# A change to a kernel

A Trainium2 kernel in Tile for eight cores. Each change is traced through the code before it is run; then its result is given, and at the end why.

## The inputs

From the reference program:

~~~python
D_MODEL = 1024
BATCH = 1
SEQ = 2048
DEPTH = 2
HEAD_DIM = 64
Q_HEADS = 8
KV_HEADS = 2
GROUP = Q_HEADS // KV_HEADS
ATTN_WIDTH = Q_HEADS * HEAD_DIM
KV_WIDTH = KV_HEADS * HEAD_DIM
WINDOW = 128
BLOCK = 128
POOL_WIDTH = D_MODEL - ATTN_WIDTH
POOL_WINDOWS = (2, 4, 8, 16)
POOL_GROUPS = len(POOL_WINDOWS)
POOL_GC = POOL_WIDTH // POOL_GROUPS
EVEN_IN = ATTN_WIDTH + 2 * KV_WIDTH + ATTN_WIDTH + POOL_WIDTH + POOL_WIDTH
EVEN_MIX = ATTN_WIDTH + POOL_WIDTH
CONV_WIDTH = D_MODEL
CONV_K = 31
ODD_IN = 3 * CONV_WIDTH
EPS = 1e-6
NEG = -1e30
N_EVEN = (DEPTH + 1) // 2
N_ODD = DEPTH // 2
kernel_name = "hybrid_swa_pool_conformer_sandwich"
_drawn_inputs = setup_float32
def setup_float32(seed: int = 0) -> dict:
    key = jax.random.key(0)
    ks = jax.random.split(key, 16)
    f32 = jnp.float32
    nrm = lambda k, shape, s: jax.random.normal(k, shape, f32) * s
    return {
        'x': nrm(ks[0], (BATCH, SEQ, D_MODEL), 1.0),
        'pre_norm': 1.0 + nrm(ks[1], (DEPTH, D_MODEL), 0.05),
        'post_norm': 1.0 + nrm(ks[2], (DEPTH, D_MODEL), 0.05),
        'a_w_in': nrm(ks[3], (N_EVEN, D_MODEL, EVEN_IN), D_MODEL ** -0.5),
        'a_sinks': nrm(ks[4], (N_EVEN, Q_HEADS), 0.5),
        'b_pool_w': nrm(ks[5], (N_EVEN, POOL_GROUPS, POOL_GC, POOL_GC), POOL_GC ** -0.5),
        'b_pool_scale': 1.0 + nrm(ks[6], (N_EVEN, POOL_WIDTH), 0.1),
        'ab_w_out': nrm(ks[7], (N_EVEN, EVEN_MIX, D_MODEL), EVEN_MIX ** -0.5),
        'c_w_in': nrm(ks[8], (N_ODD, D_MODEL, ODD_IN), D_MODEL ** -0.5),
        'c_dw_w': nrm(ks[9], (N_ODD, CONV_K, 1, CONV_WIDTH), CONV_K ** -0.5),
        'c_dw_b': nrm(ks[10], (N_ODD, CONV_WIDTH), 0.02),
        'c_ln_g': 1.0 + nrm(ks[11], (N_ODD, CONV_WIDTH), 0.05),
        'c_ln_b': nrm(ks[12], (N_ODD, CONV_WIDTH), 0.02),
        'c_w_out': nrm(ks[13], (N_ODD, CONV_WIDTH, D_MODEL), CONV_WIDTH ** -0.5),
    }
def setup_float32(seed=0):
    import zlib
    import numpy as np
    out = dict(_drawn_inputs(seed))
    spreads = {}
    factors = {'a_sinks': 4.598, 'c_ln_b': 4.863}
    for name, (base, spread) in spreads.items():
        noise = np.random.default_rng([zlib.crc32(name.encode()), seed]).standard_normal(out[name].shape)
        drawn = base * np.exp(spread * noise) if base else spread * noise
        out[name] = __import__('jax').numpy.asarray(drawn.astype(out[name].dtype))
    for name, factor in factors.items():
        out[name] = (out[name] * factor).astype(out[name].dtype)
    return out
def setup_inputs():
    return {k: jnp.asarray(v).astype(jnp.bfloat16) for k, v in setup_float32(0).items()}
~~~

## The kernel

This version passes the check below.

~~~python
import numpy as np
import ml_dtypes
import concourse.bass as bass
import concourse.tile as tile
from concourse import mybir
from concourse.libnrt import PhysicalAddress, logical_to_physical_core_id
from concourse.replica_groups import get_dma_mask_from_physical
BF = mybir.dt.bfloat16
F32 = mybir.dt.float32
AF = mybir.ActivationFunctionType
ALU = mybir.AluOpType
AX = mybir.AxisListType
D = 1024
EPS = 1e-6
NEG = -1e30
GROUPS = [list(range(8))]
def input_shard_spec():
    return {}
def _tables():
    bf = ml_dtypes.bfloat16
    ident = np.eye(128, dtype=np.float32)
    q = np.arange(128)[:, None]
    j = np.arange(128)[None, :]
    prev = (j > q)
    dist = np.where(prev, 128 + q - j, q - j).astype(np.float32)
    slopes = 2.0 ** (-8.0 * np.arange(1, 9) / 8)
    bias = np.stack([-s * dist for s in slopes], axis=1).reshape(128, 1024)
    lt = (q <= j).astype(np.float32)
    m32 = np.tile(np.eye(32, dtype=np.float32), (4, 1))
    ca = np.concatenate([ident, m32], axis=1)
    cb = np.concatenate([bias, np.tile(lt, (1, 4)), prev.astype(np.float32) * NEG], axis=1)
    pm = np.tile(prev, (1, 4)).astype(np.int16)
    percore = np.zeros((8, 128, 66), np.float32)
    for c in range(8):
        percore[c, :, 0] = 1.0 if c > 0 else 0.0
        percore[c, :, 1] = 0.0 if c > 0 else 1.0
        for g, w in enumerate((2, 4, 8, 16)):
            for t in range(16):
                cnt = min(w, t + 1) if c == 0 else w
                percore[c, :, 2 + g * 16 + t] = w / cnt
    return ca.astype(bf), cb.astype(bf), pm, percore
def kernel(tc, ins, outs):
    nc = tc.nc
    V, S, G, T = nc.vector, nc.scalar, nc.gpsimd, nc.tensor
    out = outs[0]
    ca_np, cb_np, pm_np, pc_np = _tables()
    ca_d = nc.inline_tensor(ca_np, "k_ca")
    cb_d = nc.inline_tensor(cb_np, "k_cb")
    pm_d = nc.inline_tensor(pm_np, "k_pm")
    pc_d = nc.inline_tensor(pc_np, "k_pc")
    NCB = cb_np.shape[1]
    x = ins["x"]
    pid = nc.partition_id()
    pidv = V.partition_id()
    from contextlib import ExitStack
    with ExitStack() as es:
        wp = es.enter_context(tc.sbuf_pool(name="wp", bufs=1))
        ps = es.enter_context(tc.psum_pool(name="ps", bufs=8))
        wk = es.enter_context(tc.sbuf_pool(name="wk", bufs=2))
        dp = es.enter_context(tc.tile_pool(name="dp", bufs=1, space=bass.MemoryType.DRAM))
        s0 = ExitStack()
        l0 = s0.enter_context(tc.sbuf_pool(name="l0", bufs=1))
        def bank(shape, dt=F32):
            return ps.tile(shape, dt, name="bank", tag="bank")
        wA = l0.tile([128, 8, 2304], BF, name="wA")
        wO = l0.tile([128, 8, D], BF, name="wO")
        xs = wp.tile([128, 3, D], BF, name="xs")
        ca = wp.tile([128, ca_np.shape[1]], BF, name="ca")
        nc.scalar.dma_start(out=ca[:], in_=ca_d[:, :])
        ident, m32 = ca[:, 0:128], ca[:, 128:160]
        rowsA = l0.tile([16, 128], BF, name="rowsA")
        nc.scalar.dma_start(out=rowsA[:], in_=ins["pre_norm"].rearrange("l (n p) -> (l n) p", p=128))
        for t in (2, 1):
            nc.sync.dma_start(out=xs[:, t, :], in_=x[0, bass.ds(pid * 256 + (t - 1) * 128, 128), :])
        nc.sync.dma_start(out=xs[:, 0, :], in_=x[0, bass.ds(((pid + 7) % 8) * 256 + 128, 128), :])
        aw = ins["a_w_in"][0].rearrange("(k p) n -> p k n", p=128)
        pc = wp.tile([128, 66], F32, name="pc")
        nc.sync.dma_start(out=pc[:], in_=pc_d[bass.ds(pid, 1), :, :].rearrange("o p f -> p (o f)"))
        nc.sync.dma_start(out=wA[:, :, 512:768], in_=aw[:, :, 512:768])
        dww = wp.tile([31, D], BF, name="dww")
        nc.sync.dma_start(out=dww[:], in_=ins["c_dw_w"][0, :, 0, :])
        nc.sync.dma_start(out=wA[:, :, 0:512], in_=aw[:, :, 0:512])
        cb = l0.tile([128, NCB], BF, name="cb")
        nc.sync.dma_start(out=cb[:], in_=cb_d[:, :])
        bias = cb[:, 0:1024].rearrange("p (h j) -> p h j", h=8)
        ltm = cb[:, 1024:1536]
        negp = cb[:, 1536:1664]
        pmk = l0.tile([128, 512], mybir.dt.int16, name="pmk")
        nc.sync.dma_start(out=pmk[:], in_=pm_d[:, :])
        sink = wp.tile([128, 8], BF, name="sink")
        nc.sync.dma_start(out=sink[:], in_=ins["a_sinks"][0:1, :].partition_broadcast(128))
        rowsB = l0.tile([28, 128], BF, name="rowsB")
        r0 = 0
        for src, n in ((ins["b_pool_scale"][0, :], 4), (ins["c_dw_b"][0, :], 8),
                       (ins["c_ln_g"][0, :], 8), (ins["c_ln_b"][0, :], 8)):
            nc.sync.dma_start(out=rowsB[r0:r0 + n, :], in_=src.rearrange("(n p) -> n p", p=128))
            r0 += n
        for lo, hi in ((1280, 1792), (1792, 2304), (768, 1280)):
            nc.sync.dma_start(out=wA[:, :, lo:hi], in_=aw[:, :, lo:hi])
        pw = l0.tile([128, 4, 128], BF, name="pw")
        nc.sync.dma_start(out=pw[:], in_=ins["b_pool_w"][0].rearrange("g c d -> c g d"))
        ow = ins["ab_w_out"][0]
        nc.sync.dma_start(out=wO[:, 4:8, :], in_=ow[512:1024, :].rearrange("(k p) n -> p k n", p=128))
        nc.sync.dma_start(out=wO[0:64, 0:4, :], in_=ow[0:256, :].rearrange("(k p) n -> p k n", p=64))
        nc.sync.dma_start(out=wO[64:128, 0:4, :], in_=ow[256:512, :].rearrange("(k p) n -> p k n", p=64))
        pgs = wp.tile([128, 2, D], BF, name="pgs")
        for l in range(2):
            nc.sync.dma_start(out=pgs[:, l, :], in_=ins["post_norm"][l:l + 1, :].partition_broadcast(128))
        wab = wp.tile([128, 8, 2048], BF, name="wab")
        wg = wp.tile([128, 8, 1024], BF, name="wg")
        cw = ins["c_w_in"][0].rearrange("(k p) n -> p k n", p=128)
        for lo in (1024, 0, 1536, 512):
            nc.sync.dma_start(out=wab[:, :, lo:lo + 512], in_=cw[:, :, lo:lo + 512])
        nc.sync.dma_start(out=wg[:], in_=cw[:, :, 2048:3072])
        junk = wp.tile([128, D], BF, name="junk")
        ones = wp.tile([128, 1], BF, name="ones")
        V.memset(ones[:], 1.0 / D)
        onesf = wp.tile([128, 128], F32, name="onesf")
        V.memset(onesf[:], 1.0)
        dum = wp.tile([128, 1], F32, name="dum")
        onesb = wp.tile([128, 128], BF, name="onesb")
        V.memset(onesb[:], 1.0)
        wT = l0.tile([128, 8, 32], BF, name="wT")
        V.memset(wT[:], 0.0)
        nhalf = wp.tile([128, 4], F32, name="nhalf")
        G.memset(nhalf[:], -0.5)
        def rstd_of(r, ss, more=0.0):
            G.tensor_scalar(r, ss, more, EPS, ALU.add, ALU.add)
            G.tensor_tensor(r, r, nhalf[:, 0:1], ALU.pow)
        ms = es.enter_context(tc.manual_schedule(engines={mybir.EngineType.PE, mybir.EngineType.Activation,
                                                          mybir.EngineType.DVE, mybir.EngineType.Pool}))
        S.activation(dum[:], onesf[:, 0:1], AF.Exp)
        warm = bank([128, 128])
        def warm_up(n):
            for _ in range(n):
                T.matmul(warm[:], onesb[:], onesb[:], start=True, stop=True)
        warm_up(36)
        vpa = bank([128, 16], BF)
        T.transpose(vpa[:], rowsA[:], ident[0:16, 0:16])
        pre = wp.tile([128, 16], F32, name="pre")
        g0, g1 = pre[:, 0:8], pre[:, 8:16]
        def to_features(xn, gvec, dst, c0):
            tp = bank([128, 8, 128], BF)
            for k in range(8):
                T.transpose(tp[:, k, :], xn[:, k * 128:(k + 1) * 128], ident)
            for k, m in ((0, 2), (2, 5)):
                V.tensor_tensor(dst[:, k:m, c0:c0 + 128], tp[:, k:m], gvec[:, k:m].unsqueeze(2).broadcast_to([128, m - k, 128]), ALU.mult)
            for k in range(5, 8):
                S.activation(dst[:, k, c0:c0 + 128], tp[:, k], AF.Copy, scale=gvec[:, k:k + 1])
        hT = l0.tile([128, 8, 384], BF, name="hT")
        ss0 = wp.tile([128, 4], F32, name="ss0")
        rs0 = wp.tile([128, 3], F32, name="rs0")
        S.activation(junk[:, 0:512], xs[:, 2, 0:512], AF.Square, scale=1.0 / 32, accum_out=ss0[:, 2:3])
        pooled = l0.tile([128, 4, 256], BF, name="pooled")
        V.tensor_tensor_reduce(pooled[:, 2:4].rearrange("p g s -> p (g s)"), xs[:, 2, 512:1024], xs[:, 2, 512:1024], 1.0 / D, 0.0, ALU.mult, ALU.add, ss0[:, 3:4])
        S.activation(junk[:], xs[:, 1, :], AF.Square, scale=1.0 / 32, accum_out=ss0[:, 1:2])
        S.activation(junk[:], xs[:, 0, :], AF.Square, scale=1.0 / 32, accum_out=ss0[:, 0:1])
        for t in (2, 1, 0):
            rstd_of(rs0[:, t:t + 1], ss0[:, t:t + 1], ss0[:, 3:4] if t == 2 else 0.0)
            if t == 0:
                G.tensor_tensor(rs0[:, 0:1], rs0[:, 0:1], pc[:, 0:1], ALU.mult)
        def normed(t):
            xn = wk.tile([128, D], BF, name="xn", tag="xn%d" % t, bufs=1)
            V.tensor_scalar(xn[:], xs[:, t, :], rs0[:, t:t + 1], None, ALU.mult)
            return xn
        xnB = normed(2)
        V.tensor_copy(pre[:], vpa[:])
        xnA = normed(1)
        warm_up(8)
        to_features(xnB, g0, hT, 256)
        warm_up(8)
        to_features(xnA, g0, hT, 128)
        KORD = (0, 1, 5, 2, 3, 4, 6, 7)
        def proj(ps_ap, w, rhs, c0, n):
            for k in KORD:
                T.matmul(ps_ap, w(k), rhs[:, k, c0:c0 + n], start=(k == 0), stop=(k == 7))
        def wcols(w, lo):
            return lambda k: w[:, k, lo:lo + 128]
        def proj_heads(ps_ap, lo, g, c0=128, n=256):
            for k in range(8):
                for b in range(2):
                    c = lo + 256 * b + 64 * g
                    T.matmul(ps_ap[64 * b:64 * b + 64], wA[:, k, c:c + 64], hT[:, k, c0:c0 + n],
                             start=(k == 0), stop=(k == 7))
        vs = l0.tile([128, 3, 128], BF, name="vs")
        vp = bank([128, 3, 128])
        def vproj(t):
            for k in range(8):
                T.matmul(vp[:, t], hT[:, k, t * 128:(t + 1) * 128], wA[:, k, 640:768], start=(k == 0), stop=(k == 7))
        vproj(2)
        vproj(1)
        to_features(normed(0), g0, hT, 0)
        cW = wp.tile([128, 32, 8, 32], BF, name="cW")
        wv = l0.tile([128, 8, 4, 8], BF, name="wv")
        def build_cw(ct):
            G.tensor_tensor(cW[:, ct * 4:ct * 4 + 4].rearrange("p g i c -> p (g i) c"),
                            m32.unsqueeze(1).broadcast_to([128, 32, 32]),
                            wv[:, ct].rearrange("p g i -> p (g i)").unsqueeze(2).broadcast_to([128, 32, 32]), ALU.mult)
        wtp = bank([128, 8, 32], BF)
        for ct in range(8):
            T.transpose(wtp[:, ct, 0:31], dww[:, ct * 128:(ct + 1) * 128], ident[0:31, 0:31])
        V.tensor_scalar(wT[:, :, 0:31], wtp[:, :, 0:31], 0.5, None, ALU.mult)
        nsink = wp.tile([128, 8], F32, name="nsink")
        V.tensor_scalar(nsink[:], sink[:], -1.0, None, ALU.mult)
        bias0 = l0.tile([128, 8, 128], BF, name="bias0")
        V.scalar_tensor_tensor(bias0[:], negp.unsqueeze(1).broadcast_to([128, 8, 128]), pc[:, 1:2],
                               bias, ALU.mult, ALU.add)
        qT = l0.tile([128, 4, 256], BF, name="qT")
        kT = l0.tile([128, 384], BF, name="kT")
        for gp in range(2):
            qp = bank([128, 2, 256])
            for e in range(2):
                proj_heads(qp[:, e], 0, 2 * gp + e)
            if gp == 0:
                S.mul(qT[:, 0:2], qp[:], 0.125)
                wvp = bank([128, 4, 8, 8])
                for gq in range(4):
                    for j in range(4):
                        T.matmul(wvp[32 * j:32 * j + 32, gq], ident[:, 32 * gq:32 * gq + 32], wT[:, :, 8 * j:8 * j + 8],
                                 start=True, stop=True)
                V.tensor_copy(wv[:], wvp[:].rearrange("p g c i -> p c g i"))
                for ct in range(3):
                    build_cw(ct)
            else:
                V.tensor_scalar(qT[:, 2:4], qp[:], 0.125, None, ALU.mult)
        kp = bank([128, 384])
        proj(kp[:], wcols(wA, 512), hT, 0, 384)
        S.copy(kT[:], kp[:])
        vproj(0)
        V.tensor_copy(vs[:], vp[:])
        vd = l0.tile([128, 2, 128], BF, name="vd")
        G.tensor_tensor(vd[:], vs[:, 1:3], vs[:, 0:2], ALU.subtract)
        vpb = bank([128, 28], BF)
        T.transpose(vpb[:], rowsB[:], ident[0:28, 0:28])
        vec = wp.tile([128, 28], F32, name="vec")
        V.tensor_copy(vec[:], vpb[:])
        psc, dwb, lng, lnb = vec[:, 0:4], vec[:, 4:12], vec[:, 12:20], vec[:, 20:28]
        def score_mm(qb, kvs=(0, 1)):
            bk = {kv: [bank([128, 4, 128]), bank([128, 4, 128])] for kv in kvs}
            for g in range(4):
                for n in range(2):
                    for kv in kvs:
                        r = slice(64 * kv, 64 * kv + 64)
                        c0 = 128 + qb * 128 - 128 * n
                        T.matmul(bk[kv][n][:, g], qT[r, g, qb * 128:qb * 128 + 128], kT[r, c0:c0 + 128], start=True, stop=True)
            return bk
        Ps = [l0.tile([128, 8, 128], BF, name="P%d" % i) for i in range(2)]
        def sm_max(qb, kv, bk):
            cur, prv = bk[kv]
            mrg = wk.tile([128, 4, 128], F32, name="mrg", tag="ptmp0")
            V.copy_predicated(cur[:], pmk[:].rearrange("p (g j) -> p g j", g=4), prv[:])
            nm = wk.tile([128, 4], F32, name="nm", tag="nm")
            for g in range(4):
                h = 4 * kv + g
                V.tensor_tensor_reduce(mrg[:, g], cur[:, g], bias0[:, h] if qb == 0 else bias[:, h], -1.0,
                                       nsink[:, h:h + 1], ALU.add, ALU.min, nm[:, g:g + 1])
            es_ = wk.tile([128, 4], F32, name="es", tag="es")
            V.tensor_tensor(es_[:], nm[:], nsink[:, 4 * kv:4 * kv + 4], ALU.subtract)
            return mrg, nm, es_
        def sm_exp(qb, kv, st_):
            mrg, nm, es_ = st_
            sm = wk.tile([128, 4], F32, name="sm", tag="sm")
            for g in range(4):
                S.activation(Ps[qb][:, 4 * kv + g], mrg[:, g], AF.Exp, scale=-1.0, bias=nm[:, g:g + 1], accum_out=sm[:, g:g + 1])
            S.activation(es_[:], es_[:], AF.Exp)
            return sm
        def sm_norm(qb, kv, st_, sm):
            es_ = st_[2]
            P = Ps[qb][:, 4 * kv:4 * kv + 4]
            V.tensor_tensor(sm[:], sm[:], es_[:], ALU.add)
            V.reciprocal(sm[:], sm[:])
            for g in range(4):
                V.tensor_scalar(P[:, g], P[:, g], sm[:, g:g + 1], None, ALU.mult)
        us = l0.tile([128, 4, 272], F32, name="us")
        sga = l0.tile([128, 4, 256], BF, name="sga")
        sgb = l0.tile([128, 4, 256], BF, name="sgb")
        mixT = l0.tile([128, 8, 256], BF, name="mixT")
        def u_mm(g):
            up = bank([128, 272])
            proj(up[:], wcols(wA, 1280 + 128 * g), hT, 112, 272)
            return up
        psum = l0.tile([128, 4, 272], F32, name="psum")
        def pool_sum(g):
            cur, w = us[:, g], 1
            for step in range(g + 1):
                nx = psum[:, g] if step == g else wk.tile([128, 272], F32, name="pl", tag="pl%d" % (step % 2), bufs=1)
                lo = 2 * w - 1
                G.tensor_tensor(nx[:, lo:272], cur[:, lo:272], cur[:, lo - w:272 - w], ALU.add)
                cur, w = nx, 2 * w
            G.tensor_tensor(cur[:, 16:32], cur[:, 16:32], pc[:, 2 + 16 * g:18 + 16 * g], ALU.mult)
        def pool_fin(g):
            V.scalar_tensor_tensor(pooled[:, g], psum[:, g, 16:272], 1.0 / (2 << g), us[:, g, 16:272], ALU.mult, ALU.subtract)
        def gate_pair(lo, i):
            gp = bank([128, 2, 256])
            for e in range(2):
                proj(gp[:, e], wcols(wA, lo + 128 * (2 * i + e)), hT, 128, 256)
            return gp
        def ga_tile(t):
            gp = bank([128, 4, 128])
            for g in range(4):
                proj_heads(gp[:, g], 768, g, 128 + 128 * t, 128)
            return gp
        def ga_ev(gp, t):
            S.activation(sga[:, :, 128 * t:128 * t + 128], gp[:], AF.Silu)
        def gate_ev(gp, dst, i):
            S.activation(dst[:, 2 * i:2 * i + 2], gp[:], AF.Silu)
        def att_tr(qb, kv):
            tp = bank([128, 4, 128], BF)
            for g in range(4):
                T.transpose(tp[:, g], Ps[qb][:, 4 * kv + g], ident)
            pa_ = wk.tile([128, 512], BF, name="pta", tag="pta")
            S.copy(pa_[:], tp[:].rearrange("p g j -> p (g j)"))
            pc_ = wk.tile([128, 512], BF, name="ptc", tag="ptc")
            V.tensor_tensor(pc_[:], pa_[:], ltm, ALU.mult)
            return pa_, pc_
        def att_pv(qb, pts):
            ya = bank([128, 4, 128])
            for n, w in ((0, vs[:, qb]), (1, vd[:, qb])):
                for kv in range(2):
                    yr = ya[64 * kv:64 * kv + 64].rearrange("p g j -> p (g j)")
                    T.matmul(yr, w[:, 64 * kv:64 * kv + 64], pts[kv][n][:], start=(n == 0), stop=(n == 1))
            return ya
        def att_mix(qb, ya):
            V.tensor_tensor(mixT[:, 0:4, qb * 128:(qb + 1) * 128], ya[:], sga[:, :, qb * 128:(qb + 1) * 128], ALU.mult)
        def out_part(yp, lhs, t, w, ks, first, last, n0=0):
            for n in range(n0, n0 + len(yp)):
                for k in ks:
                    T.matmul(yp[n - n0][:], lhs[:, k, t * 128:(t + 1) * 128], w[:, k, n * 512:(n + 1) * 512],
                             start=(first and k == ks[0]), stop=(last and k == ks[-1]))
        def banks2():
            return [bank([128, 512]), bank([128, 512])]
        def post(l, yp, resid, dst, act=False):
            sq = wk.tile([128, 4], F32, name="sq", tag="sq")
            tmp = []
            for n, p in enumerate(yp):
                w = p[:].shape[-1]
                c = sum(q[:].shape[-1] for q in yp[:n])
                S.activation(junk[:, 0:w], p[:], AF.Square, scale=1.0 / 32, accum_out=sq[:, n:n + 1])
                tm = wk.tile([128, 512], F32, name="ptmp", tag="ptmp%d" % (n % 2))[:, 0:w]
                V.tensor_tensor(tm, p[:], pgs[:, l, c:c + w], ALU.mult)
                tmp.append((tm, c, w))
                if act and n + 2 == len(yp):
                    G.tensor_scalar(sq[:, 3:4], sq[:, 0:1], EPS, None, ALU.add)
                    G.tensor_tensor(sq[:, 3:4], sq[:, 3:4], sq[:, 1:2], ALU.add)
                if n == 0:
                    yield
            if act:
                S.activation(sq[:, 3:4], sq[:, len(yp) - 1:len(yp)], AF.Sqrt, bias=sq[:, 3:4])
                V.reciprocal(sq[:, 3:4], sq[:, 3:4])
            else:
                rstd_of(sq[:, 3:4], sq[:, 0:1], sq[:, 1:2])
            yield
            if act:
                tm, c, w = tmp.pop()
                S.activation(tm, tm, AF.Copy, scale=sq[:, 3:4])
                G.tensor_tensor(dst[:, c:c + w], tm, resid[:, c:c + w], ALU.add)
            for tm, c, w in tmp:
                V.scalar_tensor_tensor(dst[:, c:c + w], tm, sq[:, 3:4], resid[:, c:c + w], ALU.mult, ALU.add)
        x1 = wp.tile([128, 2, D], F32, name="x1")
        h1T = wp.tile([128, 8, 256], BF, name="h1T")
        ss1 = wp.tile([128, 2, 4], F32, name="ss1")
        def boundary(t, yp):
            yield from post(0, yp, xs[:, t + 1], x1[:, t])
            q = ss1[:, t]
            for n in range(2):
                S.activation(junk[:, 0:512], x1[:, t, n * 512:(n + 1) * 512], AF.Square, scale=1.0 / 32,
                             accum_out=q[:, n:n + 1])
            rstd_of(q[:, 3:4], q[:, 0:1], q[:, 1:2])
            yield
            xn = wk.tile([128, D], BF, name="xn", tag="xn%d" % t, bufs=1)
            V.tensor_scalar(xn[:, 0:512], x1[:, t, 0:512], q[:, 3:4], None, ALU.mult)
            S.activation(xn[:, 512:1024], x1[:, t, 512:1024], AF.Copy, scale=q[:, 3:4])
            yield
            to_features(xn, g1, h1T, t * 128)
        LO, HI = (0, 1, 2, 3), (4, 5, 6, 7)
        b1 = score_mm(1)
        up = [u_mm(0), u_mm(1)]
        b0 = score_mm(0, (0,))
        s10 = sm_max(1, 0, b1)
        S.copy(us[:, 0], up[0][:])
        e10 = sm_exp(1, 0, s10)
        S.copy(us[:, 1], up[1][:])
        s11 = sm_max(1, 1, b1)
        pool_sum(0)
        pool_sum(1)
        up = [u_mm(2), u_mm(3)]
        e11 = sm_exp(1, 1, s11)
        sm_norm(1, 0, s10, e10)
        S.copy(us[:, 2], up[0][:])
        S.copy(us[:, 3], up[1][:])
        pool_sum(2)
        pool_sum(3)
        for ct in range(3, 8):
            build_cw(ct)
        s00 = sm_max(0, 0, b0)
        e00 = sm_exp(0, 0, s00)
        b0 = score_mm(0, (1,))
        sm_norm(1, 1, s11, e11)
        s01 = sm_max(0, 1, b0)
        gb0 = gate_pair(1792, 0)
        t1 = [att_tr(1, 0), att_tr(1, 1)]
        e01 = sm_exp(0, 1, s01)
        S.activation(dum[:], onesf[:, 0:1], AF.Silu)
        pool_fin(0)
        pool_fin(1)
        pool_fin(2)
        gb1 = gate_pair(1792, 1)
        gate_ev(gb0, sgb, 0)
        gate_ev(gb1, sgb, 1)
        sm_norm(0, 0, s00, e00)
        gaB = ga_tile(1)
        ga_ev(gaB, 1)
        ya1 = att_pv(1, t1)
        pool_fin(3)
        yp = [bank([128, 2, 256]), bank([128, 2, 256])]
        for g in range(4):
            T.matmul(yp[g // 2][:, g % 2], pw[:, g], pooled[:, g], start=True, stop=True)
        for g in range(4):
            V.scalar_tensor_tensor(mixT[:, 4 + g], yp[g // 2][:, g % 2], psc[:, g:g + 1], sgb[:, g], ALU.mult, ALU.mult)
        att_mix(1, ya1)
        sm_norm(0, 1, s01, e01)
        ypB = banks2()
        out_part(ypB, mixT, 1, wO, HI, True, False)
        t0 = [att_tr(0, 0), att_tr(0, 1)]
        out_part(ypB, mixT, 1, wO, LO, False, True)
        gaA = ga_tile(0)
        bB = boundary(1, ypB)
        next(bB)
        next(bB)
        ga_ev(gaA, 0)
        ya0 = att_pv(0, t0)
        ypA = banks2()
        out_part(ypA, mixT, 0, wO, HI, True, False)
        next(bB)
        att_mix(0, ya0)
        next(bB)
        out_part(ypA[0:1], mixT, 0, wO, LO, False, True)
        for _ in bB:
            pass
        out_part(ypA[1:2], mixT, 0, wO, LO, False, True, 1)
        bA = boundary(0, ypA)
        s0.close()
        l1 = es.enter_context(tc.sbuf_pool(name="l1", bufs=1, reuse_waits="tile"))
        wD = l1.tile([128, 8, D], BF, name="wD")
        nc.sync.dma_start(out=wD[:], in_=ins["c_w_out"][0].rearrange("(k p) n -> p k n", p=128))
        glu = l1.tile([128, 8, 264], BF, name="glu")
        G.memset(glu[:, :, 256:264], 0.0)
        def ab(ct, c0, n):
            bk = bank([128, 2, n])
            proj(bk[:, 0], wcols(wab, 1024 + 128 * ct), h1T, c0, n)
            proj(bk[:, 1], wcols(wab, 128 * ct), h1T, c0, n)
            th = wk.tile([128, n], BF, name="th", tag="th")
            S.activation(th[:], bk[:, 0], AF.Tanh, scale=0.5)
            V.scalar_tensor_tensor(glu[:, ct, c0:c0 + n], th[:], 1.0, bk[:, 1], ALU.add, ALU.mult)
        snd = l1.tile([128, 8, 32], BF, name="snd")
        rcv = l1.tile([128, 8, 8, 32], BF, name="rcv")
        gd = dp.tile([D, 264], BF, name="gd")
        G4 = l1.tile([128, 32, 288], BF, name="G4")
        gdr = gd[:].rearrange("(t g c) s -> c t g s", t=4, g=8)
        def bounce(cp):
            (G if cp == 2 else S).dma_start(out=gd[cp * 256:(cp + 1) * 256, :].rearrange("(t p) s -> p t s", p=128),
                        in_=glu[:, 2 * cp:2 * cp + 2, :])
            for j in range(4):
                nc.sync.dma_start(out=G4[32 * j:32 * j + 32, cp * 8:cp * 8 + 8, 30 - 8 * j:287 - 8 * j],
                                  in_=gdr[:, cp, :, 0:257])
        next(bA)
        next(bA)
        ab(0, 128, 128)
        next(bA)
        with tc.collective(replica_groups=GROUPS, shared_outs=[rcv[:]], sems=1) as cc:
            ab(1, 128, 128)
            ab(2, 128, 128)
            next(bA)
            for ct in range(3, 7):
                ab(ct, 128, 128)
            for _ in bA:
                pass
            ab(7, 128, 128)
            V.tensor_copy(snd[:], glu[:, :, 224:256])
            inc = cc.remote_dma_broadcast_einops(rcv[:].rearrange("p r c s -> p r (c s)"), snd[:].rearrange("p c s -> p (c s)"),
                                                 remote_sem=cc.sems[0], repeat="R p f -> S p R f")
            for ct in range(4):
                ab(ct, 0, 128)
                if ct % 2:
                    bounce(ct // 2)
            cc.wait_inc(cc.sems[0], inc, acquire=[rcv[:]])
        hal = l1.tile([128, 8, 32], BF, name="hal")
        V.tensor_scalar(hal[:], rcv[:, bass.ds((pidv + 7) % 8, 1)].rearrange("p o c s -> p (o c) s"), pc[:, 0:1], None, ALU.mult)
        G4h = G4[:].rearrange("p (t q) s -> p t q s", q=4)
        def halo(gq):
            for j in range(4):
                V.tensor_copy(G4h[32 * j:32 * j + 32, :, gq, 0:30 - 8 * j], hal[32 * gq:32 * gq + 32, :, 8 * j + 2:32])
        halo(0)
        ab(4, 0, 128)
        halo(1)
        ab(5, 0, 128)
        bounce(2)
        halo(2)
        ab(6, 0, 128)
        halo(3)
        ab(7, 0, 128)
        bounce(3)
        evs = [l1.tile([128, 8, D], BF, name="evA")[:],
               wab[:, 0:4, :].rearrange("p k n -> p (k n)").rearrange("p (r f) -> p r f", r=8)]
        cc = es.enter_context(tc.collective(replica_groups=GROUPS, shared_outs=evs, sems=14))
        sg = l1.tile([128, 8, 256], BF, name="sg")
        def gate(h, t, es_=range(4), gp=None):
            gp = gp or bank([128, 4, 128])
            for e in es_:
                proj(gp[:, e], wcols(wg, 128 * (4 * h + e)), h1T, 128 * t, 128)
            return gp
        def gate_out(gp, h, t):
            S.activation(sg[:, 4 * h:4 * h + 4, 128 * t:128 * t + 128], gp[:], AF.Silu)
        cf = l1.tile([128, 8, 256], BF, name="cf")
        csq = l1.tile([128, 8, 256], BF, name="csq")
        def conv(ct):
            cp = bank([128, 256])
            for i in range(8):
                for gq in range(4):
                    T.matmul(cp[32 * gq:32 * gq + 32, :], cW[:, ct * 4 + gq, i, :], G4[:, ct * 4 + gq, i:i + 256],
                             start=(i == 0), stop=(i == 7))
            V.tensor_scalar(cf[:, ct], cp[:], dwb[:, ct:ct + 1], None, ALU.add)
            S.activation(csq[:, ct], cp[:], AF.Square, bias=dwb[:, ct:ct + 1])
        def stats(ct):
            for t in range(2):
                for n, src in enumerate((cf, csq)):
                    T.matmul(st[:, 2 * t + n:2 * t + n + 1], src[:, ct, t * 128:(t + 1) * 128], ones[:],
                             start=(ct == 0 and t == 0 and n == 0), stop=(ct == 7 and t == 1 and n == 1))
        g01 = gate(0, 1, (0, 1))
        for ct in range(8):
            conv(ct)
        st = bank([128, 4])
        for ct in range(7):
            stats(ct)
        gate(0, 1, (2, 3), g01)
        gate_out(g01, 0, 1)
        stats(7)
        g11 = gate(1, 1)
        gate_out(g11, 1, 1)
        stv = st[:].rearrange("p (t n) -> p n t", n=2)
        mu = wp.tile([128, 2], F32, name="mu")
        V.tensor_copy(mu[:], stv[:, 0])
        var = wp.tile([128, 2], F32, name="var")
        V.tensor_tensor(var[:], mu[:], mu[:], ALU.mult)
        V.tensor_tensor(var[:], stv[:, 1], var[:], ALU.subtract)
        V.tensor_scalar(var[:], var[:], 0.0, EPS, ALU.max, ALU.add)
        rl = wp.tile([128, 2], F32, name="rl")
        for t in (1, 0):
            G.tensor_tensor(rl[:, t:t + 1], var[:, t:t + 1], nhalf[:, 0:1], ALU.pow)
        nmr = wp.tile([128, 2], F32, name="nmr")
        RB = l1.tile([128, 2, 256], BF, name="RB")
        rbp = bank([128, 2, 256])
        def rb_dg(t):
            dgs = []
            for n, src in enumerate((rl, nmr)):
                if n == 1:
                    V.scalar_tensor_tensor(nmr[:, t:t + 1], mu[:, t:t + 1], -1.0, rl[:, t:t + 1], ALU.mult, ALU.mult)
                dg = wk.tile([128, 128], BF, name="dg", tag="dg")
                V.tensor_scalar(dg[:], ident, src[:, t:t + 1], None, ALU.mult)
                dgs.append(dg)
            return dgs
        def rb_mm(t, dgs):
            for n in range(2):
                T.matmul(rbp[:, n, t * 128:(t + 1) * 128], onesb[:], dgs[n][:], start=True, stop=True)
        def rb_copy(t):
            V.tensor_copy(RB[:, :, t * 128:(t + 1) * 128], rbp[:, :, t * 128:(t + 1) * 128])
        rb_mm(1, rb_dg(1))
        rb_copy(1)
        yT = l1.tile([128, 8, 256], BF, name="yT")
        obs = [l1.tile([128, D], BF, name="ob%d" % t) for t in range(2)]
        orr = out[0].rearrange("(r t p) d -> p t r d", t=2, p=128)
        RG = tuple((r,) for r in range(1, 8))
        def send(t, sems):
            for arm in tc.SwitchCoreId([mybir.EngineType.Pool], n=256):
                me = arm.logical % 8
                def phys(r):
                    return logical_to_physical_core_id(arm.logical - me + r, arm.node_id_4)
                def mask(r):
                    return get_dma_mask_from_physical(phys(r), phys(0))
                if me == 0:
                    cc.wait_entry_barrier(synchronizes=[evs[t]])
                    for sem, rs in zip(sems, RG):
                        cc.wait_inc(sem, sum(bin(mask(r)).count("1") for r in rs),
                                    acquire=[evs[t][:, rs[0]:rs[-1] + 1]])
                else:
                    dst = PhysicalAddress.from_phys(phys(0), node_id=arm.node_id_4)
                    sem = next(sm for sm, rs in zip(sems, RG) if me in rs)
                    cc.remote_dma(evs[t][:, me], obs[t][:], remote_sem=sem, pid=dst.pnc, routing_id=dst.rid,
                                  dma_engine_mask=mask(me))
        zs = {}
        def z_of(t, h, es_=(0, 4)):
            c = slice(128 * t, 128 * t + 128)
            if (t, h) not in zs:
                zs[t, h] = wk.tile([128, 512], BF, name="z", tag=("pta", "ptc")[h])[:].rearrange("p (c s) -> p c s", c=4)
            z = zs[t, h][:, es_[0]:es_[1]]
            q, n = slice(4 * h + es_[0], 4 * h + es_[1]), es_[1] - es_[0]
            V.tensor_tensor(z, cf[:, q, c], RB[:, 0:1, c].broadcast_to([128, n, 128]), ALU.mult)
            V.tensor_tensor(z, z, RB[:, 1:2, c].broadcast_to([128, n, 128]), ALU.add)
        def z_silu(t, h):
            for e in range(4):
                ct = 4 * h + e
                S.activation(zs[t, h][:, e], zs[t, h][:, e], AF.Silu, bias=lnb[:, ct:ct + 1], scale=lng[:, ct:ct + 1])
        def y_mul(t, h, e, n):
            c, q = slice(128 * t, 128 * t + 128), slice(4 * h + e, 4 * h + e + n)
            V.tensor_tensor(yT[:, q, c], zs[t, h][:, e:e + n], sg[:, q, c], ALU.mult)
        z_of(1, 0, (0, 2))
        z_of(1, 0, (2, 4))
        z_silu(1, 0)
        z_of(1, 1, (0, 2))
        y_mul(1, 0, 0, 2)
        z_of(1, 1, (2, 4))
        z_silu(1, 1)
        g00 = gate(0, 0)
        gate_out(g00, 0, 0)
        ypB = banks2()
        def outB(n, ct):
            T.matmul(ypB[n][:], yT[:, ct, 128:256], wD[:, ct, n * 512:(n + 1) * 512], start=(ct == 0), stop=(ct == 7))
        for ct in range(2):
            for n in range(2):
                outB(n, ct)
        dg0 = rb_dg(0)
        rb_mm(0, dg0)
        y_mul(1, 0, 2, 2)
        for ct in range(2, 4):
            for n in range(2):
                outB(n, ct)
        y_mul(1, 1, 0, 2)
        rb_copy(0)
        z_of(0, 0, (0, 2))
        y_mul(1, 1, 2, 2)
        z_of(0, 0, (2, 4))
        z_silu(0, 0)
        z_of(0, 1)
        for n in range(2):
            for ct in range(4, 8):
                outB(n, ct)
        g10 = gate(1, 0)
        pB = post(1, ypB, x1[:, 1], obs[1])
        next(pB)
        y_mul(0, 0, 0, 4)
        next(pB)
        z_silu(0, 1)
        gate_out(g10, 1, 0)
        for _ in pB:
            pass
        y_mul(0, 1, 0, 4)
        S.activation(dum[:], onesf[:, 0:1], AF.Sqrt)
        ypA = [bank([128, 512]), bank([128, 256]), bank([128, 256])]
        for ks in (LO, HI):
            for p, c, w in ((ypA[0], 0, 512), (ypA[1], 512, 256), (ypA[2], 768, 256)):
                for k in ks:
                    T.matmul(p[:], yT[:, k, 0:128], wD[:, k, c:c + w], start=(k == 0), stop=(k == 7))
        send(1, cc.sems[0:7])
        for _ in post(1, ypA, x1[:, 0], obs[0], True):
            pass
        send(0, cc.sems[7:14])
        with tc.If(pid == 0):
            for t in (1, 0):
                nc.sync.dma_start(out=orr[:, t, 0], in_=obs[t][:])
                for r in (1, 2, 4, 5, 6, 3, 7):
                    nc.sync.dma_start(out=orr[:, t, r], in_=evs[t][:, r])
~~~

## The check

Each version is built for the chip and then run in the instruction-level simulator with its race detector on. The run must end, and the outputs must be finite and agree with the reference within bounds. A version can fail by a data race, a semaphore race, a deadlock, NaN or inf, wrong values, a read of memory that it has not written, or a refusal by the build. The simulator fills memory that was never written with NaN and refuses most reads of bytes that still belong to an earlier tile. Tile gives a tile its slot at its first write; tiles of one tag take their slots in the order in which the code first writes them, while other ready work may be reordered; a deadlock over slots is found when the kernel is built.

## Change 1, to the kernel above

~~~diff
--- before.py
+++ after.py
@@ -113,7 +113,7 @@
             nc.sync.dma_start(out=wab[:, :, lo:lo + 512], in_=cw[:, :, lo:lo + 512])
         nc.sync.dma_start(out=wg[:], in_=cw[:, :, 2048:3072])
         junk = wp.tile([128, D], BF, name="junk")
-        ones = wp.tile([128, 1], BF, name="ones")
+        ones = wp.tile([128, 128], BF, name="ones")
         V.memset(ones[:], 1.0 / D)
         onesf = wp.tile([128, 128], F32, name="onesf")
         V.memset(onesf[:], 1.0)
@@ -511,8 +511,9 @@
             return gp
         def gate_out(gp, h, t):
             S.activation(sg[:, 4 * h:4 * h + 4, 128 * t:128 * t + 128], gp[:], AF.Silu)
-        cf = l1.tile([128, 8, 256], BF, name="cf")
-        csq = l1.tile([128, 8, 256], BF, name="csq")
+        cs = l1.tile([128, 8, 2, 256], BF, name="cs")
+        cf, csq = cs[:, :, 0], cs[:, :, 1]
+        acc = l1.tile([128, 2, 512], BF, name="acc")
         def conv(ct):
             cp = bank([128, 256])
             for i in range(8):
@@ -520,52 +521,38 @@
                     T.matmul(cp[32 * gq:32 * gq + 32, :], cW[:, ct * 4 + gq, i, :], G4[:, ct * 4 + gq, i:i + 256],
                              start=(i == 0), stop=(i == 7))
             V.tensor_scalar(cf[:, ct], cp[:], dwb[:, ct:ct + 1], None, ALU.add)
-            S.activation(csq[:, ct], cp[:], AF.Square, bias=dwb[:, ct:ct + 1])
-        def stats(ct):
-            for t in range(2):
-                for n, src in enumerate((cf, csq)):
-                    T.matmul(st[:, 2 * t + n:2 * t + n + 1], src[:, ct, t * 128:(t + 1) * 128], ones[:],
-                             start=(ct == 0 and t == 0 and n == 0), stop=(ct == 7 and t == 1 and n == 1))
+            if ct == 7:
+                V.tensor_tensor(csq[:, ct], cf[:, ct], cf[:, ct], ALU.mult)
+            else:
+                S.activation(csq[:, ct], cp[:], AF.Square, bias=dwb[:, ct:ct + 1])
+        def csv(ct):
+            return cs[:, ct].rearrange("p n s -> p (n s)")
         g01 = gate(0, 1, (0, 1))
         for ct in range(8):
             conv(ct)
-        st = bank([128, 4])
-        for ct in range(7):
-            stats(ct)
+            if ct == 2:
+                V.tensor_tensor(acc[:, 0], csv(0), csv(1), ALU.add)
+            if ct == 4:
+                V.tensor_tensor(acc[:, 1], csv(2), csv(3), ALU.add)
+                V.tensor_tensor(acc[:, 0], acc[:, 0], acc[:, 1], ALU.add)
+            if ct == 6:
+                V.tensor_tensor(acc[:, 1], csv(4), csv(5), ALU.add)
+        st = bank([128, 2, 256])
+        for n, src in enumerate((acc[:, 0], acc[:, 1], csv(6), csv(7))):
+            T.matmul(st[:].rearrange("p n s -> p (n s)"), ones[:], src, start=(n == 0), stop=(n == 3))
         gate(0, 1, (2, 3), g01)
         gate_out(g01, 0, 1)
-        stats(7)
         g11 = gate(1, 1)
-        gate_out(g11, 1, 1)
-        stv = st[:].rearrange("p (t n) -> p n t", n=2)
-        mu = wp.tile([128, 2], F32, name="mu")
-        V.tensor_copy(mu[:], stv[:, 0])
-        var = wp.tile([128, 2], F32, name="var")
-        V.tensor_tensor(var[:], mu[:], mu[:], ALU.mult)
-        V.tensor_tensor(var[:], stv[:, 1], var[:], ALU.subtract)
-        V.tensor_scalar(var[:], var[:], 0.0, EPS, ALU.max, ALU.add)
-        rl = wp.tile([128, 2], F32, name="rl")
-        for t in (1, 0):
-            G.tensor_tensor(rl[:, t:t + 1], var[:, t:t + 1], nhalf[:, 0:1], ALU.pow)
-        nmr = wp.tile([128, 2], F32, name="nmr")
-        RB = l1.tile([128, 2, 256], BF, name="RB")
-        rbp = bank([128, 2, 256])
-        def rb_dg(t):
-            dgs = []
-            for n, src in enumerate((rl, nmr)):
-                if n == 1:
-                    V.scalar_tensor_tensor(nmr[:, t:t + 1], mu[:, t:t + 1], -1.0, rl[:, t:t + 1], ALU.mult, ALU.mult)
-                dg = wk.tile([128, 128], BF, name="dg", tag="dg")
-                V.tensor_scalar(dg[:], ident, src[:, t:t + 1], None, ALU.mult)
-                dgs.append(dg)
-            return dgs
-        def rb_mm(t, dgs):
-            for n in range(2):
-                T.matmul(rbp[:, n, t * 128:(t + 1) * 128], onesb[:], dgs[n][:], start=True, stop=True)
-        def rb_copy(t):
-            V.tensor_copy(RB[:, :, t * 128:(t + 1) * 128], rbp[:, :, t * 128:(t + 1) * 128])
-        rb_mm(1, rb_dg(1))
-        rb_copy(1)
+        mu = l1.tile([128, 256], BF, name="mu")
+        var = l1.tile([128, 256], F32, name="var")
+        rl = l1.tile([128, 256], BF, name="rl")
+        def ln_mean(t):
+            c = slice(128 * t, 128 * t + 128)
+            V.tensor_copy(mu[:, c], st[:, 0, c])
+            V.tensor_tensor(var[:, c], mu[:, c], mu[:, c], ALU.mult)
+            V.tensor_tensor(var[:, c], st[:, 1, c], var[:, c], ALU.subtract)
+            V.tensor_scalar(var[:, c], var[:, c], 0.0, EPS, ALU.max, ALU.add)
+            G.tensor_tensor(rl[:, c], var[:, c], nhalf[:, 0:1].broadcast_to([128, 128]), ALU.pow)
         yT = l1.tile([128, 8, 256], BF, name="yT")
         obs = [l1.tile([128, D], BF, name="ob%d" % t) for t in range(2)]
         orr = out[0].rearrange("(r t p) d -> p t r d", t=2, p=128)
@@ -588,14 +575,14 @@
                     cc.remote_dma(evs[t][:, me], obs[t][:], remote_sem=sem, pid=dst.pnc, routing_id=dst.rid,
                                   dma_engine_mask=mask(me))
         zs = {}
-        def z_of(t, h, es_=(0, 4)):
+        def z_mean(t, h):
             c = slice(128 * t, 128 * t + 128)
-            if (t, h) not in zs:
-                zs[t, h] = wk.tile([128, 512], BF, name="z", tag=("pta", "ptc")[h])[:].rearrange("p (c s) -> p c s", c=4)
-            z = zs[t, h][:, es_[0]:es_[1]]
-            q, n = slice(4 * h + es_[0], 4 * h + es_[1]), es_[1] - es_[0]
-            V.tensor_tensor(z, cf[:, q, c], RB[:, 0:1, c].broadcast_to([128, n, 128]), ALU.mult)
-            V.tensor_tensor(z, z, RB[:, 1:2, c].broadcast_to([128, n, 128]), ALU.add)
+            zs[t, h] = wk.tile([128, 512], BF, name="z", tag=("pta", "ptc")[h])[:].rearrange("p (c s) -> p c s", c=4)
+            V.tensor_tensor(zs[t, h], cf[:, 4 * h:4 * h + 4, c], mu[:, c].unsqueeze(1).broadcast_to([128, 4, 128]), ALU.subtract)
+        def z_scale(t, h, es_=(0, 4)):
+            z, n = zs[t, h][:, es_[0]:es_[1]], es_[1] - es_[0]
+            c = slice(128 * t, 128 * t + 128)
+            V.tensor_tensor(z, z, rl[:, c].unsqueeze(1).broadcast_to([128, n, 128]), ALU.mult)
         def z_silu(t, h):
             for e in range(4):
                 ct = 4 * h + e
@@ -603,46 +590,45 @@
         def y_mul(t, h, e, n):
             c, q = slice(128 * t, 128 * t + 128), slice(4 * h + e, 4 * h + e + n)
             V.tensor_tensor(yT[:, q, c], zs[t, h][:, e:e + n], sg[:, q, c], ALU.mult)
-        z_of(1, 0, (0, 2))
-        z_of(1, 0, (2, 4))
+        ln_mean(1)
+        z_mean(1, 0)
+        z_mean(1, 1)
+        z_scale(1, 0, (0, 2))
+        z_scale(1, 0, (2, 4))
         z_silu(1, 0)
-        z_of(1, 1, (0, 2))
+        gate_out(g11, 1, 1)
+        z_scale(1, 1)
         y_mul(1, 0, 0, 2)
-        z_of(1, 1, (2, 4))
         z_silu(1, 1)
-        g00 = gate(0, 0)
-        gate_out(g00, 0, 0)
         ypB = banks2()
         def outB(n, ct):
             T.matmul(ypB[n][:], yT[:, ct, 128:256], wD[:, ct, n * 512:(n + 1) * 512], start=(ct == 0), stop=(ct == 7))
-        for ct in range(2):
+        for ct in range(4):
             for n in range(2):
                 outB(n, ct)
-        dg0 = rb_dg(0)
-        rb_mm(0, dg0)
-        y_mul(1, 0, 2, 2)
-        for ct in range(2, 4):
-            for n in range(2):
-                outB(n, ct)
-        y_mul(1, 1, 0, 2)
-        rb_copy(0)
-        z_of(0, 0, (0, 2))
-        y_mul(1, 1, 2, 2)
-        z_of(0, 0, (2, 4))
-        z_silu(0, 0)
-        z_of(0, 1)
         for n in range(2):
             for ct in range(4, 8):
                 outB(n, ct)
+        y_mul(1, 0, 2, 2)
+        ln_mean(0)
+        y_mul(1, 1, 0, 2)
+        z_mean(0, 0)
+        y_mul(1, 1, 2, 2)
+        z_mean(0, 1)
+        z_scale(0, 0)
+        z_silu(0, 0)
+        z_scale(0, 1)
+        g00 = gate(0, 0)
         g10 = gate(1, 0)
         pB = post(1, ypB, x1[:, 1], obs[1])
         next(pB)
-        y_mul(0, 0, 0, 4)
         next(pB)
         z_silu(0, 1)
-        gate_out(g10, 1, 0)
+        gate_out(g00, 0, 0)
         for _ in pB:
             pass
+        y_mul(0, 0, 0, 4)
+        gate_out(g10, 1, 0)
         y_mul(0, 1, 0, 4)
         S.activation(dum[:], onesf[:, 0:1], AF.Sqrt)
         ypA = [bank([128, 512]), bank([128, 256]), bank([128, 256])]
~~~

### Trace

1. Hunks in order.
   - `ones` grows from [128, 1] to [128, 128] BF.
   - `cf` and `csq` become views of one tile `cs` [128, 8, 2, 256], and `acc` [128, 2, 512] BF is new.
   - `conv(7)` squares on V. `stats` goes, and partial sums in `acc` plus four matmuls into `st` [128, 2, 256] replace it.
   - `mu`, `var` and `rl` become [128, 256] in `l1`. `RB`, `nmr`, `rbp`, `rb_dg`, `rb_mm`, `rb_copy` and tag "dg" go.
   - `z_of` splits into `z_mean` and `z_scale` (tags "pta", "ptc").
   - The tail is reordered: `gate_out(g11, 1, 1)`, the `outB` loops, the `y_mul` calls, `g00` and its `gate_out`.

2. `ones` is set by `V.memset(ones[:], 1.0 / D)` over all 128 columns, and 1/1024 is exact in BF. As stationary operand, [128, 128] makes every output partition the sum over the 128 channels divided by 1024. The token statistics therefore lie along the free axis, repeated on every partition, which is the form `z_mean` needs.

3. Do the views read the right bytes? `cs[:, :, 0]` has shape [128, 8, 256] with a channel-tile step of 512 elements, and `csv(ct)` is `cs[:, ct]` flattened to 512 contiguous columns: cf in 0..255, csq in 256..511. `st` flattened matches, so `st[:, 0, c]` is the mean and `st[:, 1, c]` the mean square. Each add has two BF SBUF inputs starting at partition 0.

4. Are all eight tiles summed once? At ct=2, acc0 = 0+1. At ct=4, acc1 = 2+3 and acc0 += acc1. At ct=6, acc1 = 4+5. The matmuls take acc0, acc1, csv(6), csv(7). That covers 0..7. Rewriting acc1 at ct=6 follows the read at ct=4 in V's program order, and the tracked dependency covers the write-after-read.

5. Does `conv` still fill every square? For ct 0..6, `S.activation(csq[:, ct], cp[:], AF.Square, bias=dwb...)` does. For ct=7, V squares `cf[:, 7]`, written by the line before. All four `src` operands of the `st` matmuls are thus written before them.

6. The `st` group: 512 fp32 columns are 2048 bytes, exactly one bank. `start` is on n=0 and `stop` on n=3, with the same full region each time, so the three later matmuls accumulate on set bits. `gate(0, 1, (2, 3), g01)` uses another bank. The group is sound.

7. `ln_mean`: `var = st - var` has one PSUM input and one SBUF input, which the Trainium skill's PSUM page allows (at most one PSUM tensor input on VectorE). The Pool `pow` reads `var` and `nhalf`, both SBUF, so the ban on GpSimd touching PSUM is kept. `ln_mean(1)` precedes `z_mean(1, 0)`, and `rl[:, 128:256]` is written before `z_scale(1, 0, ...)`.

8. `z` tags: `zs[1, 0]` is on "pta" and `zs[1, 1]` on "ptc", with bufs=2. Later `zs[0, 0]` and `zs[0, 1]` take the other slot of each. The earlier users, `att_tr` tiles, have their readers earlier in the code. No wait cycle appears from these.

9. Space in `l1`: `acc` 2048 + `mu` 512 + `var` 1024 + `rl` 512 − `RB` 1024 = +3072 bytes per partition. `ones` adds 224. Up to the two `obs` tiles `l1` then comes to about 85 KB, while `l0`, which took the same region earlier, holds about 95 KB. The peak is not set by `l1`.

10. Now the tail for t=1. Who writes `yT[:, :, 128:256]` before `outB` reads it? The calls, in code order:
    - `y_mul(1, 0, 0, 2)`: q = slice(0, 2), so `yT[:, 0:2, 128:256]` is written.
    - `z_silu(1, 1)`, `ypB = banks2()`.
    - `for ct in range(4): for n in range(2): outB(n, ct)`.
    - `for n in range(2): for ct in range(4, 8): outB(n, ct)`.
    - `y_mul(1, 0, 2, 2)`, writing `yT[:, 2:4]`.
    - `y_mul(1, 1, 0, 2)`, writing `yT[:, 4:6]`; `y_mul(1, 1, 2, 2)`, writing `yT[:, 6:8]`.

11. Run the loop. Trip ct=0: `yT[:, 0, 128:256]`, written. Trip ct=1: written. Trip ct=2, n=0: `T.matmul(ypB[0][:], yT[:, 2, 128:256], wD[:, 2, 0:512], ...)`; the only writer of tile 2 in these columns is `y_mul(1, 0, 2, 2)`, which comes later. The last trip, n=1, ct=7, likewise reads `yT[:, 7]` before `y_mul(1, 1, 2, 2)`. Twelve of the sixteen matmuls read tiles that no earlier line writes.

12. Could the framework put the `y_mul` first? Its dependencies follow the traced code: a read traced before a write gives write-after-read, so the later `y_mul` must wait for the matmul. PE and DVE are moreover named in `manual_schedule`. The deleted block interleaved the `y_mul` calls with the `outB` pairs, so the read-after-write waits went with the move.

13. What lies in those bytes? `yT` gets its slot at `y_mul(1, 0, 0, 2)`, so the tile exists but only its tiles 0 and 1 hold written values for t=1. No line writes tiles 2..7 at all before this, and the t=0 columns come later still. `yT` starts about 76.9 KB into `l1`. If `l0` is laid out in code order from the same base, tiles such as the second of `Ps` and `us` held that range. Either the bytes are an earlier tile's, which the simulator refuses, or they are unwritten NaN. Both are a read before the write.

14. Remaining places, briefly. `gate_out(g11, 1, 1)` writes `sg[:, 4:8, 128:256]` before `y_mul(1, 1, ...)`, and `gate_out(g01, 0, 1)` precedes `y_mul(1, 0, ...)`. `gate_out(g00, 0, 0)` precedes `y_mul(0, 0, 0, 4)`, and `gate_out(g10, 1, 0)` precedes `y_mul(0, 1, 0, 4)`. The t=0 matmuls into `ypA` follow both t=0 `y_mul` calls. `st` is last read by `ln_mean(0)`, before `g00` and `g10` ask for banks. These hold.

15. Weighing: the statistics rewrite looks consistent, but the matmul at ct=2, n=0 reads `yT[:, 2, 128:256]` before its only writer on every schedule. Nothing found earlier would stop the run first. The forecast is a failure by reading memory not yet written, or still holding another tile's data.

Verdict before the run: it reads memory that it has not written, or goes out of bounds (chance of passing: 3 in 100).

### Result

The version read memory that it had not written, or went out of bounds.

~~~text
concourse.bass_interp.WorkerFailure: Worker process crashed during simulation: 1 (exit code 1), 2 (exit code 1), 3 (exit code 1), 4 (exit code 1), 5 (exit code 1), 6 (exit code 1), 7 (exit code 1), 8 (exit code 1)
Worker 1 raised RuntimeError: Attempt to read data for sbuf tensor yT_1718 (id: 122) accessed memory that's potentially conflicting with
- P1_448 (line 247, id: 46)
(The other workers' errors are in this exception's `raised`, and on stderr.)
~~~

## Trying a fix

Steps 10 to 13 found this. The read of `yT_1718` (id 122) is `outB` for tile 2, traced before `y_mul(1, 0, 2, 2)`. `P1_448` (line 247, id: 46) is `Ps[1]`, the earlier owner step 13 names. Each `outB` loop has to follow the `y_mul` calls for its tiles.

~~~diff
--- before.py
+++ after.py
@@ -604,15 +604,15 @@
         def outB(n, ct):
             T.matmul(ypB[n][:], yT[:, ct, 128:256], wD[:, ct, n * 512:(n + 1) * 512], start=(ct == 0), stop=(ct == 7))
+        y_mul(1, 0, 2, 2)
         for ct in range(4):
             for n in range(2):
                 outB(n, ct)
-        for n in range(2):
-            for ct in range(4, 8):
-                outB(n, ct)
-        y_mul(1, 0, 2, 2)
         ln_mean(0)
         y_mul(1, 1, 0, 2)
         z_mean(0, 0)
         y_mul(1, 1, 2, 2)
+        for n in range(2):
+            for ct in range(4, 8):
+                outB(n, ct)
         z_mean(0, 1)
         z_scale(0, 0)
~~~

Tiles 0 to 3 of `yT` are written before the first loop and 4 to 7 before the second, so all sixteen matmuls read written bytes. No tile or bank is added, and DVE keeps its order. The `y_mul` inputs come from activations that need only earlier PE work, so no cycle forms. What stays open is the accuracy of BF `acc`, `mu` and `rl`, which the crash hid; averaging over 1024 channels should keep it within bounds. Chance of passing: 90 in 100.

The patched version passed the check.

The pass confirms the order: `yT` tiles 0 to 3, then 4 to 7, are written before their reads. The patch cures the fault. It gives up the unbroken run of sixteen `outB` matmuls, since the second loop waits for the last t=1 `y_mul`. The message names no instruction, so tile 2 is the likely read, not a shown one. BF accuracy was checked only in the simulator; the patched version was not run on a chip.

## Why change 1 failed

The deciding rule comes from Tile's tracing in code order: a read traced before its writer makes the write wait, so the read gets old bytes. Before the change each group of `outB` calls stood behind the `y_mul` calls for its tiles.

By sizes in code order, tile 2's t=1 columns lie at 78208 to 78464, inside `Ps[1]` at 76544 to 78592; later tiles' lie beyond it.

A chip would be harmed too (not run): by the code, those matmuls would multiply leftover bytes instead of the values meant for `yT`, and nothing recomputes `ypB`.

The trace in hindsight. The forecast before the run was right. Step 11 decided it, and its count holds: 6 tiles times 2 halves gives the twelve bad matmuls. Step 12 rightly showed that the later writers must wait for the reads. Step 13's start of about 76.9 KB recounts to 76928 bytes. It left open an earlier tile's bytes or unwritten NaN, and the message settles that for the earlier tile. Its layout was an assumption about placement, though the message agrees with it. Here the bytes were an earlier tile's, and the simulator refused the read. Step 9's +3072 and 224 recount correctly. The patched version's pass bears out step 15, that the statistics rewrite is consistent, within the check's bounds.

To carry over. When a change regroups matmuls that were interleaved with the producers of their operand, list for each loop trip the slice read and check that its writer stands earlier in the code, because Tile turns a later writer into a write that waits for the read.
